# A change to a kernel

A Trainium2 kernel in raw Bass. Each change is traced through the code before it is run; then its result is given, and at the end why.

## The inputs

From the reference program:

~~~python
D_MODEL = 1024
BATCH = 1
SEQ = 256
DEPTH = 1
DEC_BATCH = 1
DEC_SEQ = 64
PAST_LEN = 128
CHUNK = 64
MIX_WIDTH = D_MODEL
SB_HEAD_DIM = 64
SB_WIDTH = MIX_WIDTH // 2
SB_HEADS = SB_WIDTH // SB_HEAD_DIM
ML_HEAD_DIM = 128
ML_WIDTH = MIX_WIDTH - SB_WIDTH
ML_HEADS = ML_WIDTH // ML_HEAD_DIM
CONV_W = 4
QBLK = 128
N_EXPERTS = 32
TOP_K = 4
D_FF = D_MODEL
SWIGLU_LIMIT = 7.0
SWIGLU_ALPHA = 1.702
MOE_BLK = 128
EPS = 1e-6
SPLITS = (SB_WIDTH, 2 * SB_WIDTH, 3 * SB_WIDTH, 3 * SB_WIDTH + 2 * ML_WIDTH,
          3 * SB_WIDTH + 3 * ML_WIDTH, 3 * SB_WIDTH + 3 * ML_WIDTH + 2 * ML_HEADS)
IN_COLS = 3 * SB_WIDTH + 4 * ML_WIDTH + 2 * ML_HEADS
kernel_name = "streaming_sb_mlstm_moe_adaln"
~~~

The reference program's inputs, by name, type and shape:

~~~text
x_prompt: float32 [1, 256, 1024]
x_sample: float32 [1, 64, 1024]
c_prompt: float32 [1, 1024]
c_sample: float32 [1, 1024]
cache_sb_k: float32 [1, 1, 128, 8, 64]
cache_sb_v: float32 [1, 1, 128, 8, 64]
state_conv: float32 [1, 1, 3, 1024]
state_mlstm_c: float32 [1, 1, 4, 128, 128]
state_mlstm_n: float32 [1, 1, 4, 128]
state_mlstm_m: float32 [1, 1, 4]
w_ada: float32 [1, 1024, 6144]
b_ada: float32 [1, 6144]
g_norm1: float32 [1, 1024]
w_in: float32 [1, 1024, 3592]
g_q: float32 [1, 64]
g_k: float32 [1, 64]
w_conv: float32 [1, 4, 1024]
b_conv: float32 [1, 1024]
b_gate: float32 [1, 8]
g_head: float32 [1, 128]
w_out: float32 [1, 1024, 1024]
g_norm2: float32 [1, 1024]
w_router: float32 [1, 1024, 32]
b_router: float32 [1, 32]
w_gu: float32 [1, 32, 1024, 2048]
b_gu: float32 [1, 32, 2048]
w_down: float32 [1, 32, 1024, 1024]
b_down: float32 [1, 32, 1024]
~~~

## The kernel

This version passes the check below. Parts that the changes do not touch are left out, as marked.

~~~python
from contextlib import ExitStack
import numpy as np
import concourse.bass as bass
from concourse import mybir
ALU = mybir.AluOpType
ACT = mybir.ActivationFunctionType
AX_X = mybir.AxisListType.X
F32 = mybir.dt.float32
BF16 = mybir.dt.bfloat16
U32 = mybir.dt.uint32
I32 = mybir.dt.int32
P = 128
D = 1024
KD = D // P
TP, TS = 256, 64
T = TP + TS
TILES = ((0, 128), (128, 128), (256, 64))
PAST = 128
SBH, SBD = 8, 64
MLH, MLD = 4, 128
CW = 4
RAWW = CW - 1 + TP + CW - 1 + TS
CONVW = RAWW - (CW - 1)
CS = TP + CW - 1
NE, TOPK = 32, 4
CAP = 96
SWIGLU_LIMIT, SWIGLU_ALPHA = 7.0, 1.702
CHC = 256
SLOTS = 12
ADA1, SBP, MLP, ADA2, WO = 8, 6, 8, 16, 4
PRE = ADA1 + SBP + MLP + ADA2 + WO
S0 = PRE % SLOTS
PASSES = -(-T // CAP)
A, C, B, E, DP = slice(0, 128), slice(128, 256), slice(256, 384), slice(384, 448), slice(448, 512)
AC, BE, ACBE = slice(0, 256), slice(256, 448), slice(0, 448)
SMALL = {}
_at = 0
for _n, _w in (("g1", 8), ("g2", 8), ("b_ada", 48), ("b_conv", 8), ("w_conv", 8 * CW), ("gq", 1), ("gk", 1), ("gh", 1),
               ("n0", MLH), ("cT", 16), ("m0b", MLH), ("b_router", NE), ("eps", 1), ("conv_past", 8 * 3),
               ("bgate", 2), ("m0c", 1), ("w_router", KD * NE)):
    SMALL[_n] = (_at, _at + _w)
    _at += _w
NSMALL = _at
CONST = {}
_at = 0
for _n, _w in (("ident", P), ("ones", P), ("tri", P), ("blk", P), ("mask_s", 448), ("mask_i", 448), ("sel", MLH * P),
               ("iota_e", NE), ("iota_c", CAP)):
    CONST[_n] = (_at, _at + _w)
    _at += _w
NCONST = _at
class Chain:
    def __init__(self, eng, sem):
        self.eng, self.sem, self.n = eng, sem, 0
    def step(self, ins):
        ins.then_inc(self.sem, 1)
        self.n = self.n + 1
    def wait(self):
        self.eng.wait_ge(self.sem, self.n)
    def __call__(self, ins):
        self.step(ins)
        self.wait()
def build(nc, xT, small, const, b_gu, b_down, kcT, vc, c0, c0T, w_ada, w_in, w_out, w_gu, w_down,
          yT, koT, voT, convo, co, no, mo):
    ctx = ExitStack()
    with ctx:
        def sb(name, shape, dt=F32):
            return ctx.enter_context(nc.sbuf_tensor(name, shape, dt))
        def sem(name):
            return ctx.enter_context(nc.semaphore(name))
        ring = sb("ring", [P, SLOTS, 8, CHC])
        csb = sb("csb", [P, NCONST])
        ssb = sb("ssb", [P, NSMALL])
        x = sb("x", [P, KD, T])
        h = sb("h", [P, KD, T])
        wgate = sb("wgate", [P, KD, 8])
        tiny = sb("tiny", [P, 400])
        WORK = 18760
        work = sb("work", [P, WORK])
        bank = [ctx.enter_context(nc.psum_tensor(f"bank{i}", [P, 512], F32)) for i in range(8)]
        def K(name):
            return csb[:, CONST[name][0]:CONST[name][1]]
        def Sm(name):
            return ssb[:, SMALL[name][0]:SMALL[name][1]]
        ident, ones, tri, blk = K("ident"), K("ones"), K("tri"), K("blk")
        mask_s, mask_i, iota_e, iota_c = K("mask_s"), K("mask_i"), K("iota_e"), K("iota_c")
        sel = K("sel").rearrange("p (h n) -> p h n", h=MLH)
        wrout = Sm("w_router").rearrange("p (k e) -> p k e", k=KD)
        eps = Sm("eps")
        def region(start):
            at = [start]
            def take(*dims, dt=F32):
                n = int(np.prod(dims))
                cols = n if dt == F32 else n // 2
                v = work[:, at[0]:at[0] + cols]
                at[0] += cols
                assert at[0] <= WORK, at[0]
                if dt != F32:
                    v = v.bitcast(dt)
                if len(dims) > 1:
                    names = "abcd"[:len(dims)]
                    v = v.rearrange(f"p ({' '.join(names)}) -> p {' '.join(names)}", **dict(zip(names, dims)))
                return v
            return take, at
        take, at = region(0)
        q = take(4, T)
        k = take(4, 384)
        vT = take(4, T)
        kc = take(4, PAST)
        vpast = take(512)
        vtok = take(3, 512)
        end_sb = at[0]
        raw = take(8, RAWW)
        y = take(8, CONVW)
        mo_g = take(4, T)
        mix = take(8, T)
        mvT = mix[:, 4:8, :]
        scr = take(6, 512)
        take2, at2 = region(0)
        mq = take2(4, T)
        mk = take2(4, 384)
        mvtok = take2(3, 512)
        mktok = take2(3, 512)
        assert at2[0] <= end_sb
        sgy = raw.rearrange("p a b -> p (a b)")[:, 0:8 * CONVW].rearrange("p (a b) -> p a b", a=8)
        take3, at3 = region(end_sb + 8 * RAWW)
        C0 = take3(MLH, P)
        C0T = take3(MLH, P)
        Cout = take3(2, MLH, P)
        hh = take3(T)
        assert at3[0] <= end_sb + 8 * RAWW + 8 * CONVW
        sq = mix
        take4, _ = region(0)
        h2p = take4(3, 3, D, dt=BF16)
        xg = take4(KD, CAP)
        act = take4(8, CAP)
        ub = take4(4, CAP)
        gc = take4(2, CAP)
        lc = take4(2, CAP)
        sg = take4(2, CAP)
        oT = take4(8, CAP)
        otok = take4(D)
        spread = take4(T)
        pick = take4(3, CAP, dt=BF16)
        wpick = take4(3, CAP)
        acc = take4(8, T)
        res = take4(2, 512)
        member = take4(3, NE)
        gate = take4(3, NE)
        rank = take4(3, NE)
        lg = take4(3, NE)
        bgu = take4(NE, 16)
        bdn = take4(NE, 8)
        tat = [0]
        def tn(*dims, dt=F32):
            n = int(np.prod(dims))
            v = tiny[:, tat[0]:tat[0] + n]
            tat[0] += n
            if dt != F32:
                v = v.bitcast(dt)
            if len(dims) > 1:
                names = "abcd"[:len(dims)]
                v = v.rearrange(f"p ({' '.join(names)}) -> p {' '.join(names)}", **dict(zip(names, dims)))
            return v
        cs = tn(KD, 2)
        mod = tn(48, 2)
        s1 = tn(KD, 2)
        s2 = tn(KD, 2)
        gqs = tn(1)
        gtok = tn(3, 8)
        acol = tn(3, MLH)
        nout = tn(2, MLH)
        mout = tn(2)
        top = tn(3, 8)
        topi = tn(3, 8, dt=U32)
        topf = tn(3, 8)
        negv = tn(3)
        rs4 = tn(3)
        cnt = tn(NE)
        cmax = tn(1)
        cmaxi = tn(1, dt=I32)
        rows = sb("rows", [P, 4, T])
        ld_small = sem("ld_small")
        ld_side = sem("ld_side")
        ld_bias = sem("ld_bias")
        ld_state = sem("ld_state")
        slot_full = [sem(f"slot_full{i}") for i in range(SLOTS)]
        v_chain, a_chain, g_chain = sem("v_chain"), sem("a_chain"), sem("g_chain")
        v_init = sem("v_init")
        csig = sem("csig")
        cs_ready = sem("cs_ready")
        xsq_ready = sem("xsq_ready")
        ss1_ps = sem("ss1_ps")
        rstd1_ready = sem("rstd1_ready")
        hs_ready = sem("hs_ready")
        h_ready = sem("h_ready")
        ada_used = sem("ada_used")
        mod1_ready = sem("mod1_ready")
        mod2_ready = sem("mod2_ready")
        proj_ps = sem("proj_ps")
        sq_ready = sem("sq_ready")
        proj_done = sem("proj_done")
        nss_ps = sem("nss_ps")
        nrs_ready = sem("nrs_ready")
        qk_ready = sem("qk_ready")
        vtr_ps = sem("vtr_ps")
        vtok_ready = sem("vtok_ready")
        gates_ps = sem("gates_ps")
        gtok_ready = sem("gtok_ready")
        grow_ps = sem("grow_ps")
        frow_ready = sem("frow_ready")
        flog_ready = sem("flog_ready")
        rows_ready = sem("rows_ready")
        conv_ready = sem("conv_ready")
        z_ps = sem("z_ps")
        l_ready = sem("l_ready")
        sp_ready = sem("sp_ready")
        spm_ready = sem("spm_ready")
        between_ps = sem("between_ps")
        t_ready = sem("t_ready")
        e_ready = sem("e_ready")
        a_ready = sem("a_ready")
        av_ps = sem("av_ps")
        av_done = sem("av_done")
        sgy_ready = sem("sgy_ready")
        mkq_ready = sem("mkq_ready")
        ktr_ps = sem("ktr_ps")
# ... lines 227 to 247 left out
        state_out = sem("state_out")
# ... lines 249 to 262 left out
        hi_ready = sem("hi_ready")
        r_ready = sem("r_ready")
# ... lines 265 to 291 left out
        conv_stored = sem("conv_stored")
        state_stored = sem("state_stored")
        y_stored = sem("y_stored")
        def tok(tt):
            return slice(TILES[tt][0], TILES[tt][0] + TILES[tt][1])
        SEQ = ((slice(0, TP), 0), (slice(TP, T), 1))
        def expert_chunks(e):
            gu = w_gu.rearrange("o e (k p) n -> (o e) p k n", p=P)
            dn = w_down.rearrange("o e (k p) n -> (o e) p k n", p=P)
            out = []
            for j in range(4):
                out.append(gu[e, :, :, j * CHC:(j + 1) * CHC])
                out.append(gu[e, :, :, D + j * CHC:D + (j + 1) * CHC])
            for j in range(4):
                out.append(dn[e, :, :, j * CHC:(j + 1) * CHC])
            return out
        def expert_turn(j):
            return (S0 + j) % SLOTS, (PRE + j) // SLOTS
        def used_before(n):
            if n < ADA1:
                return ada_used, n + 1
            n -= ADA1
            if n < SBP + MLP:
                return proj_ps, 2 * n + 2
            n -= SBP + MLP
            if n < ADA2:
                return ada_used, ADA1 + n + 1
            return xo_ps, 2 * (n - ADA2) + 2
        def used_expert(j, turn):
            if j < 8:
                return (gu_ps if j % 2 else glu_used), turn * 4 + (j // 2 + 1)
            return (dn_ps if j % 2 else dn_used), turn * 2 + ((j - 8) // 2 + 1)
# ... lines 324 to 342 left out
        def _(sp):
# ... lines 344 to 359 left out
            def load_expert(e, turn):
                for j, src in enumerate(expert_chunks(e)):
                    sp.wait_ge(*used_expert(j, turn - 1))
                    sp.dma_start(ring[:, expert_turn(j)[0]], src).then_inc(slot_full[expert_turn(j)[0]], 16)
# ... lines 364 to 377 left out
            sp.wait_ge(conv_stored, 16 * 2)
            sp.wait_ge(state_stored, 16 * 3)
        @block.tensor
        def _(pe):
            mm = nc.tensor.matmul
            used = [0]
            def chunk():
                n = used[0]
                pe.wait_ge(slot_full[n % SLOTS], 16 * (n // SLOTS + 1))
                used[0] += 1
                return ring[:, n % SLOTS]
# ... lines 389 to 394 left out
            def ada_tiles(n, dst, first):
                for c in range(n):
                    w = chunk()
                    for i in range(2):
                        t = 2 * (first + c) + i
                        for kk in range(KD):
                            last = mm(dst(t), w[:, kk, i * P:(i + 1) * P], cs[:, kk, :], start=kk == 0, stop=kk == KD - 1)
                    last.then_inc(ada_used, 1)
# ... lines 403 to 406 left out
            def proj():
                t = tile[0]
                if t % 2 == 0:
                    hold[0] = chunk()
                w = hold[0]
                if t >= 2:
                    pe.wait_ge(*((sq_ready, t - 1) if t < 10 else (proj_done, t - 9)))
                for kk in range(KD):
                    last = mm(bank[t % 2][:, 0:T], w[:, kk, (t % 2) * P:(t % 2 + 1) * P], h[:, kk, :], start=kk == 0, stop=kk == KD - 1)
                last.then_inc(proj_ps, 1)
                tile[0] += 1
            def nss(i):
                if i >= 2:
                    pe.wait_ge(nrs_ready, i - 1)
                pe.wait_ge(sq_ready, i + 1)
                mm(bank[6 + i % 2][:, 0:T], blk, scr[:, i % 2, 0:T], start=True, stop=True).then_inc(nss_ps, 1)
# ... lines 423 to 449 left out
            def z_of(hd):
                r0 = 64 * (hd % 2)
                r = slice(r0, r0 + 64)
                c = hd // 2
                zb = bank[2 + hd % 2]
                if hd >= 2:
                    pe.wait_ge(t_ready, hd - 1)
                mm(zb[:, AC], k[r, c, 0:128], q[r, c, 0:256], start=True, stop=True)
                mm(zb[:, B], k[r, c, 128:256], q[r, c, 128:256], start=True, stop=True)
                mm(zb[:, E], k[r, c, 256:384], q[r, c, 256:320], start=True, stop=True)
                mm(zb[:, DP], kc[r, c, :], q[r, c, 256:320], start=True, stop=True).then_inc(z_ps, 1)
            def between_of(hd):
                pe.wait_ge(spm_ready, hd + 1)
                if hd >= 2:
                    pe.wait_ge(t_ready, hd - 1)
                sp_ = scr[:, 3 * (hd % 2) + 1, :]
                bb = bank[4 + hd % 2]
                mm(bb[:, :], tri, sp_, start=True, stop=False)
                mm(bb[:, C], ones, sp_[:, B], start=False, stop=False)
                mm(bb[:, DP], ones, sp_[:, E], start=False, stop=True).then_inc(between_ps, 1)
# ... lines 470 to 513 left out
            def ml_scores(i):
                if i:
                    pe.wait_ge(w_ready, i)
                mm_ = mm(bank[3][:, 0:T], sel[0:MLH, i, :], rows[0:MLH, 1, :], start=True, stop=True)
                mm_.then_inc(mb_ps, 1)
                mm(bank[4][:, 0:T], sel[0:MLH, i, :], rows[0:MLH, 3, :], start=True, stop=True).then_inc(mt_ps, 1)
                if i:
                    pe.wait_ge(s_ready, i)
                mm(bank[2][:, AC], mk[:, i, 0:128], mq[:, i, 0:256], start=True, stop=True)
                mm(bank[2][:, B], mk[:, i, 128:256], mq[:, i, 128:256], start=True, stop=True)
                mm(bank[2][:, E], mk[:, i, 256:384], mq[:, i, 256:320], start=True, stop=True).then_inc(st_ps, 1)
            def ml_values(i):
                S_ = scr[:, 1, :]
# ... lines 527 to 551 left out
            def ml_norm(i):
                pe.wait_ge(hsq_ready, i + 1)
                if i:
                    pe.wait_ge(hrs_ready, i)
                mm(bank[7][:, 0:T], ones, scr[:, 5, 0:T], start=True, stop=True).then_inc(hss_ps, 1)
# ... lines 557 to 617 left out
            def weights(j, turn):
                slot, rounds = expert_turn(j)
                pe.wait_ge(slot_full[slot], (turn + (rounds + 1)) * 16)
                return ring[:, slot]
# ... lines 622 to 634 left out
            def down(turn, first):
                pe.wait_ge(act_ready, turn * 4 + 4)
                for m in range(4):
                    w = weights(8 + m, turn)
                    if m % 2 == 0 and not first:
                        pe.wait_ge(dn_ready, turn * 2 + (m // 2 - 1))
                    for i in range(2):
                        for kk in range(8):
                            c0_ = (2 * (m % 2) + i) * CAP
                            last = mm(bank[D0 + m // 2][:, c0_:c0_ + CAP], w[:, kk, i * P:(i + 1) * P], act[:, kk, :],
                                      start=kk == 0, stop=kk == 7)
                    last.then_inc(dn_ps if m % 2 else dn_used, 1)
            def back(turn):
                for half in range(2):
                    pe.wait_ge(dn_ready, turn * 2 + (half + 1))
                    pe.wait_ge(acc_ready, turn * 8 + 1)
                    for c in range(4):
                        last = nc.tensor.transpose(bank[R0 + half][0:CAP, c * P:(c + 1) * P], oT[:, half * 4 + c, :], ident)
                    last.then_inc(otr_ps, 1)
                pe.wait_ge(wpick_ready, turn * 3 + 3)
                for tt, (t0, n) in enumerate(TILES):
                    last = nc.tensor.transpose(bank[X0][0:CAP, t0:t0 + n], wpick[0:n, tt, :], ident[0:n, 0:n])
                last.then_inc(str_ps, 1)
            def scatter(half, turn):
                if half == 0:
                    pe.wait_ge(otok_ready, turn * 2 + 2)
                    pe.wait_ge(spread_ready, turn + 1)
                for c in range(half * 4, half * 4 + 4):
                    if c >= 2:
                        pe.wait_ge(acc_ready, turn * 8 + c)
                    mm(bank[R0 + c % 2][:, 0:T], otok[0:CAP, c * P:(c + 1) * P], spread[0:CAP, :], start=True, stop=True).then_inc(sc_ps, 1)
# ... lines 666 to 679 left out
            def finish(turn):
                back(turn)
                scatter(0, turn)
                scatter(1, turn)
            passes(pe, lambda turn, e, b: gather(turn), expert, finish)
        @block.scalar
        def _(act_):
# ... lines 687 to 689 left out
            def copy(out, in_):
                return fn(out, in_, ACT.Copy)
# ... lines 692 to 700 left out
            def rstd(out, ps, n, ready):
                chain(fn(out, ps, ACT.Ln, bias=eps, scale=1.0 / n))
                fn(out, out, ACT.Exp, scale=-0.5).then_inc(ready, 1)
# ... lines 704 to 725 left out
            def nrs(i):
                act_.wait_ge(nss_ps, i + 1)
                if i >= 2:
                    act_.wait_ge(qk_ready, i - 1)
                rstd(scr[:, 2 + i % 2, 0:T], bank[6 + i % 2][:, 0:T], SBD, nrs_ready)
# ... lines 731 to 769 left out
            with nc.allow_non_contiguous_dma(reason="one element per head"):
                act_.dma_start(mo, rows[0:MLH, 3, TP - 1:T:TS]).then_inc(state_stored, 16)
            for tt, (t0, n) in enumerate(TILES):
                act_.wait_ge(mvtr_ps, tt + 1)
                copy(mvtok[0:n, tt, :], bank[3 + tt][0:n, :]).then_inc(mvtok_ready, 1)
            def hrs(i):
                act_.wait_ge(hss_ps, i + 1)
                rstd(scr[:, 5, 0:T], bank[7][:, 0:T], MLD, hrs_ready)
# ... lines 778 to 788 left out
            act_.wait_ge(state_out, MLH)
            act_.dma_start(co.rearrange("s h v k -> v (s h) k"), Cout.rearrange("p s h k -> p (s h) k")).then_inc(state_stored, 16)
            act_.dma_start(no, nout.rearrange("p s h -> p (s h)")).then_inc(state_stored, 16)
            for kk in range(KD):
                act_.wait_ge(x1_ready, 2 * kk + 2)
# ... lines 794 to 812 left out
                act_.wait_ge(r_ready, i + 1)
                copy(h2p[0:n, 1, tt, hc], res[0:n, i % 2, :]).then_inc(mid_ready, 1)
            def gathered(turn):
                for half in range(2):
                    act_.wait_ge(gath_ps, turn * 2 + (half + 1))
                    copy(xg[:, half * 4:half * 4 + 4, :], bank[half][:, 0:4 * CAP].rearrange("p (c n) -> p c n", c=4)).then_inc(xg_ready, 1)
            def sigm(j, turn):
                act_.wait_ge(gc_ready, turn * 4 + (j + 1))
                fn(sg, gc, ACT.Sigmoid, scale=SWIGLU_ALPHA).then_inc(sg_ready, 1)
            def turned(turn):
                for half in range(2):
                    act_.wait_ge(otr_ps, turn * 2 + (half + 1))
                    copy(otok[0:CAP, half * 512:half * 512 + 512], bank[6 + half][0:CAP, :]).then_inc(otok_ready, 1)
                act_.wait_ge(str_ps, turn + 1)
                copy(spread[0:CAP, :], bank[0][0:CAP, 0:T]).then_inc(spread_ready, 1)
            def expert(turn, e, first, begins, ends):
                sigm(0, turn)
                if not begins:
                    turned(turn - 1)
                sigm(1, turn)
                sigm(2, turn)
                sigm(3, turn)
                if not ends:
                    gathered(turn + 1)
            passes(act_, lambda turn, e, b: gathered(turn), expert, turned)
        @block.vector
        def _(v):
            chain = Chain(v, v_chain)
            ts, tt_, stt, cp = nc.vector.tensor_scalar, nc.vector.tensor_tensor, nc.vector.scalar_tensor_tensor, nc.vector.tensor_copy
            v.wait_ge(ld_small, 16 * 4)
            nc.vector.memset(k[:, :, T:384], 0.0).then_inc(v_init, 1)
            nc.vector.memset(raw[:, :, 0:CW - 1], 0.0).then_inc(v_init, 1)
            cp(raw[:, :, CW - 1 + TP:CS + CW - 1], Sm("conv_past").rearrange("p (c w) -> p c w", c=8)).then_inc(v_init, 1)
            chain.step(ts(gqs, Sm("gq"), SBD ** -0.5, None, ALU.mult))
            nc.vector.memset(acol[64:128, 2, :], 0.0)
            v.wait_ge(csig, 1)
            tt_(cs, Sm("cT").rearrange("p (k s) -> p k s", k=KD), cs, ALU.mult).then_inc(cs_ready, 1)
            def mod_of(t0, t1, ps):
                return tt_(mod[:, t0:t1, :], ps[:, 2 * t0:2 * t1].rearrange("p (t s) -> p t s", s=2),
                           Sm("b_ada")[:, t0:t1].unsqueeze(2).broadcast_to([P, t1 - t0, 2]), ALU.add)
            def scaled(out, t0, g):
                return stt(out, mod[:, t0:t0 + KD, :], 1.0, Sm(g).unsqueeze(2).broadcast_to([P, KD, 2]), ALU.add, ALU.mult)
            v.wait_ge(ada_used, ADA1)
            mod_of(0, 16, bank[2]).then_inc(mod1_ready, 1)
            v.wait_ge(mod1_ready, 1)
            chain(scaled(s1, 8, "g1"))
            v.wait_ge(rstd1_ready, 1)
            for kk in range(KD):
                for cols, sq_ in SEQ:
                    stt(h[:, kk, cols], x[:, kk, cols], s1[:, kk, sq_:sq_ + 1], scr[:, 2, cols], ALU.mult, ALU.mult).then_inc(hs_ready, 1)
            for i in range(8):
                dst = q[:, i, :] if i < 4 else k[:, i - 4, 0:T]
                v.wait_ge(nrs_ready, i + 1)
                stt(dst, dst, gqs if i < 4 else Sm("gk"), scr[:, 2 + i % 2, 0:T], ALU.mult, ALU.mult).then_inc(qk_ready, 1)
            v.wait_ge(gates_ps, 1)
            cp(gtok[:, 0:2, :], bank[5][:, 0:16].rearrange("p (t g) -> p t g", t=2))
            cp(gtok[0:64, 2, :], bank[5][0:64, 16:24]).then_inc(gtok_ready, 1)
            for tt, (t0, n) in enumerate(TILES):
                v.wait_ge(vtr_ps, tt + 1)
                cp(vtok[0:n, tt, :], bank[2 + tt][0:n, :]).then_inc(vtok_ready, 1)
            v.wait_ge(grow_ps, 1)
            r4 = slice(0, MLH)
            chain.step(ts(rows[r4, 0, :], bank[6][r4, 0:T], Sm("bgate")[r4, 0:1], None, ALU.add))
            ts(rows[r4, 1, :], bank[7][r4, 0:T], Sm("bgate")[r4, 1:2], None, ALU.add).then_inc(frow_ready, 1)
            def gate_rows():
                v.wait_ge(flog_ready, 1)
                chain(stt(rows[r4, 1, :], rows[r4, 1, :], 0.0, rows[r4, 2, :], ALU.min, ALU.subtract))
                one = ones[r4, 0:1]
                for cols, sq_ in SEQ:
                    n = cols.stop - cols.start
                    chain.step(nc.vector.tensor_tensor_scan(rows[r4, 2, cols], one.broadcast_to([MLH, n]), rows[r4, 1, cols], 0.0, ALU.mult, ALU.add))
                chain.wait()
                chain(tt_(rows[r4, 0, :], rows[r4, 0, :], rows[r4, 2, :], ALU.subtract))
                for cols, sq_ in SEQ:
                    n = cols.stop - cols.start
                    chain.step(nc.vector.tensor_tensor_scan(rows[r4, 1, cols], one.broadcast_to([MLH, n]), rows[r4, 0, cols],
                                                            Sm("m0c")[r4, :] if sq_ else 0.0, ALU.mult, ALU.max))
                chain.wait()
                tt_(rows[r4, 3, :], rows[r4, 2, :], rows[r4, 1, :], ALU.add).then_inc(rows_ready, 1)
            def conv(j):
                wc = Sm("w_conv")[:, j * CW:(j + 1) * CW]
                v.wait_ge(proj_done, 5 + j)
                chain(ts(y[:, j, :], raw[:, j, 0:CONVW], wc[:, 0:1], Sm("b_conv")[:, j:j + 1], ALU.mult, ALU.add))
                for tap in range(1, CW):
                    ins = stt(y[:, j, :], raw[:, j, tap:tap + CONVW], wc[:, tap:tap + 1], y[:, j, :], ALU.mult, ALU.add)
                    if tap < CW - 1:
                        chain(ins)
                    else:
                        ins.then_inc(conv_ready, 1)
            for i in range(SBH + 2):
                if 1 <= i <= SBH:
                    v.wait_ge(between_ps, i)
                    t_ = scr[:, 3 * ((i - 1) % 2) + 2, :]
                    chain.wait()
                    tt_(t_, t_, bank[4 + (i - 1) % 2][:, :], ALU.subtract).then_inc(t_ready, 1)
                if i >= 3 and i % 2:
                    v.wait_ge(av_ps, i - 1)
                    cp(mix[:, (i - 3) // 2, :], bank[6][:, 0:T]).then_inc(av_done, 1)
                if i < SBH:
                    v.wait_ge(l_ready, i + 1)
                    b3 = 3 * (i % 2)
                    zb = bank[2 + i % 2][:, :]
                    stt(scr[:, b3 + 1, :], zb, 0.0, scr[:, b3, :], ALU.max, ALU.add).then_inc(sp_ready, 1)
                    if i >= 2:
                        v.wait_ge(av_ps, i - 1)
                    chain.step(stt(scr[:, b3 + 2, :], zb, 0.0, scr[:, b3, :], ALU.min, ALU.subtract))
                if 1 <= i <= 4:
                    conv(2 * i - 2)
                    conv(2 * i - 1)
                if i == 5:
                    gate_rows()
            v.wait_ge(sb_stored, 32)
            v.wait_ge(sgy_ready, 1)
            for cols, src in ((slice(0, TP), slice(0, TP)), (slice(TP, T), slice(CS, CONVW))):
                tt_(mq[:, :, cols], y[:, 0:4, src], sgy[:, 0:4, src], ALU.mult)
                stt(mk[:, :, cols], y[:, 4:8, src], MLD ** -0.5, sgy[:, 4:8, src], ALU.mult, ALU.mult)
            nc.vector.memset(mk[:, :, T:384], 0.0).then_inc(mkq_ready, 1)
            for tt, (t0, n) in enumerate(TILES):
                v.wait_ge(ktr_ps, tt + 1)
                cp(mktok[0:n, tt, :], bank[tt][0:n, :]).then_inc(ktok_ready, 1)
            v.wait_ge(acol_ps, 1)
            cp(acol[:, 0:2, :], bank[6][:, 0:8].rearrange("p (t h) -> p t h", t=2))
            cp(acol[0:64, 2, :], bank[6][0:64, 8:12]).then_inc(acol_ready, 1)
            v.wait_ge(acol_ready, 1)
            v.wait_ge(ld_state, 32)
            def ml_weights(i):
                Mb = bank[3]
                v.wait_ge(mb_ps, i + 1)
                ts(scr[:, 0, AC], Mb[:, 0:256], acol[:, 0, i:i + 1], 0.0, ALU.subtract, ALU.max)
                ts(scr[:, 0, B], Mb[:, 128:256], acol[:, 1, i:i + 1], 0.0, ALU.subtract, ALU.max)
                ts(scr[:, 0, E], Mb[:, 256:320], acol[:, 2, i:i + 1], 0.0, ALU.subtract, ALU.max).then_inc(wtmp_ready, 1)
                v.wait_ge(w_ready, i + 1)
                v.wait_ge(st_ps, i + 1)
                tt_(scr[:, 1, ACBE], bank[2][:, ACBE], scr[:, 0, ACBE], ALU.mult).then_inc(s_ready, 1)
                tt_(scr[:, 3, 0:64], mq[:, i, TP:T], scr[:, 3, 192:256], ALU.mult)
                ts(scr[:, 3, 64:192], ones, Sm("n0")[:, i:i + 1], None, ALU.mult).then_inc(qw_ready, 1)
                hc = slice(i * P, (i + 1) * P)
                ts(scr[:, 2, 0:128], mktok[:, 0, hc], scr[:, 0, 255:256], None, ALU.mult)
                ts(scr[:, 2, 128:256], mktok[:, 1, hc], scr[:, 0, 383:384], None, ALU.mult)
                ts(scr[0:64, 2, 256:384], mktok[0:64, 2, hc], scr[0:64, 0, 447:448], None, ALU.mult).then_inc(kw_ready, 1)
            def ml_out(i):
                v.wait_ge(hrs_ready, i + 1)
                chain(tt_(hh, hh, scr[:, 5, 0:T], ALU.mult))
                stt(mix[:, 4 + i, :], hh, Sm("gh"), mo_g[:, i, :], ALU.mult, ALU.mult).then_inc(mix_ready, 1)
            def ml_hidden(i):
                v.wait_ge(num_ps, i + 1)
                den = scr[:, 4, 0:T]
                chain(tt_(den, bank[6][:, 0:T], den, ALU.max))
                chain(stt(den, bank[6][:, 0:T], -1.0, den, ALU.mult, ALU.max))
                chain(nc.vector.reciprocal(den, den))
                tt_(hh, bank[5][:, 0:T], den, ALU.mult).then_inc(hd_ready, 1)
                v.wait_ge(hd_ready, i + 1)
                v.wait_ge(state_ps, i + 1)
                dec = scr[:, 3, 255:256]
                cp(Cout[:, 0, i, :], bank[1][:, 0:128])
                stt(Cout[:, 1, i, :], C0[:, i, :], dec, bank[1][:, 128:256], ALU.mult, ALU.add)
                cp(nout[:, 0, i:i + 1], bank[1][:, 256:257])
                stt(nout[:, 1, i:i + 1], Sm("n0")[:, i:i + 1], dec, bank[1][:, 257:258], ALU.mult, ALU.add).then_inc(state_out, 1)
            for i in range(MLH + 1):
                if i < MLH:
                    ml_weights(i)
                if i:
                    ml_out(i - 1)
                if i < MLH:
                    ml_hidden(i)
            v.wait_ge(ada_used, ADA1 + ADA2)
            mod_of(16, 48, bank[0]).then_inc(mod2_ready, 1)
            v.wait_ge(mod2_ready, 1)
            chain(scaled(s2, 32, "g2"))
            for t in range(8):
                v.wait_ge(xo_ps, t + 1)
                for cols, sq_ in SEQ:
                    stt(x[:, t, cols], bank[4 + t % 2][:, cols], mod[:, 16 + t, sq_:sq_ + 1], x[:, t, cols], ALU.mult, ALU.add).then_inc(x1_ready, 1)
            v.wait_ge(rstd2_ready, 1)
            v.wait_ge(x1_ready, 16)
            for kk in range(KD):
                for cols, sq_ in SEQ:
                    stt(h[:, kk, cols], x[:, kk, cols], s2[:, kk, sq_:sq_ + 1], scr[:, 2, cols], ALU.mult, ALU.mult).then_inc(hs2_ready, 1)
            nc.vector.memset(lg[64:128, 2, :], 0.0)
            v.wait_ge(logit_ps, 1)
            br = Sm("b_router")
            tt_(lg[:, 0:2, :], bank[6][:, 0:64].rearrange("p (t e) -> p t e", t=2), br.unsqueeze(1).broadcast_to([P, 2, NE]), ALU.add)
            chain(tt_(lg[0:64, 2, :], bank[6][0:64, 64:96], br[0:64, :], ALU.add))
            for tt in range(3):
                chain.step(nc.vector.max(top[:, tt, :], lg[:, tt, :]))
            chain.wait()
            for tt in range(3):
                chain.step(nc.vector.max_index(topi[:, tt, :], top[:, tt, :], lg[:, tt, :]))
            chain.wait()
            cp(topf, topi)
            ts(negv, top[:, :, 0], -1.0, None, ALU.mult).then_inc(top_ready, 1)
            v.wait_ge(top_ready, 1)
            for i in range(TOPK):
                for tt in range(3):
                    if i == 0:
                        chain.step(ts(member[:, tt, :], iota_e, topf[:, tt, 0:1], None, ALU.is_equal))
                    else:
                        chain.step(stt(member[:, tt, :], iota_e, topf[:, tt, i:i + 1], member[:, tt, :], ALU.is_equal, ALU.add))
                chain.wait()
            nc.vector.memset(member[64:128, 2, :], 0.0).then_inc(member_ready, 1)
            for i in range(6):
                tt, half = i // 2, i % 2
                n = TILES[tt][1]
                hc = slice(half * 512, half * 512 + 512)
                v.wait_ge(hi_ready, i + 1)
                tt_(res[0:n, i % 2, :], bank[i % 2][0:n, :], h2p[0:n, 0, tt, hc], ALU.subtract).then_inc(r_ready, 1)
                v.wait_ge(mid_ready, i + 1)
                tt_(h2p[0:n, 2, tt, hc], res[0:n, i % 2, :], h2p[0:n, 1, tt, hc], ALU.subtract).then_inc(lo_ready, 1)
            v.wait_ge(member_ready, 1)
            v.wait_ge(ex_ready, 3)
            chain(tt_(gate[:], gate[:], member[:], ALU.mult))
            chain(nc.vector.reduce_sum(rs4, gate[:], AX_X))
            chain(ts(rs4, rs4, 0.5, None, ALU.max))
            chain(nc.vector.reciprocal(rs4, rs4))
            chain(tt_(gate[:], gate[:], rs4.unsqueeze(2).broadcast_to([P, 3, NE]), ALU.mult))
            v.wait_ge(rank_ps, 1)
            chain(stt(rank[:], bank[5][:, 0:96].rearrange("p (t e) -> p t e", t=3), 1.0, member[:], ALU.add, ALU.mult))
            chain(ts(rank[:], rank[:], -1.0, None, ALU.add))
            chain(nc.vector.reduce_max(cmax, bank[5][:, 96:128], AX_X))
            cp(cmaxi, cmax).then_inc(cnt_ready, 1)
            v.wait_ge(state_stored, 16 * 3)
            v.wait_ge(x1_ready, 16)
            nc.vector.memset(acc, 0.0).then_inc(acc_ready, 1)
            def picks(turn, e):
                for tt, (t0, n) in enumerate(TILES):
                    ts(pick[0:n, tt, :], iota_c[0:n], rank[0:n, tt, bass.ds(e, 1)], None, ALU.is_equal).then_inc(pick_ready, 1)
            def wpicks(turn, e):
                for tt, (t0, n) in enumerate(TILES):
                    ts(wpick[0:n, tt, :], iota_c[0:n], rank[0:n, tt, bass.ds(e, 1)], gate[0:n, tt, bass.ds(e, 1)],
                           ALU.is_equal, ALU.mult).then_inc(wpick_ready, 1)
            def glu(j, turn, e):
                v.wait_ge(gu_ps, turn * 4 + (j + 1))
                bias = bgu[:, bass.ds(e, 1), 4 * j:4 * j + 4].rearrange("p a b -> p (a b)").unsqueeze(2).broadcast_to([P, 4, CAP])
                tt_(ub, bank[2 + j % 2][:, 0:4 * CAP].rearrange("p (c n) -> p c n", c=4), bias, ALU.add).then_inc(u_ready, 1)
                v.wait_ge(u_ready, turn * 4 + (j + 1))
                ts(gc, ub[:, 0:2, :], SWIGLU_LIMIT, None, ALU.min).then_inc(gc_ready, 1)
                ts(lc, ub[:, 2:4, :], SWIGLU_LIMIT, -SWIGLU_LIMIT, ALU.min, ALU.max).then_inc(lc_ready, 1)
                v.wait_ge(lc_ready, turn * 4 + (j + 1))
                stt(lc, lc, 1.0, gc, ALU.add, ALU.mult).then_inc(gl_ready, 1)
                v.wait_ge(gl_ready, turn * 4 + (j + 1))
                v.wait_ge(sg_ready, turn * 4 + (j + 1))
                tt_(act[:, 2 * j:2 * j + 2, :], lc, sg, ALU.mult).then_inc(act_ready, 1)
            def add(half, turn):
                v.wait_ge(acc_ready, turn * 8 + 1)
                for c in range(half * 4, half * 4 + 4):
                    v.wait_ge(sc_ps, turn * 8 + (c + 1))
                    tt_(acc[:, c, :], bank[6 + c % 2][:, 0:T], acc[:, c, :], ALU.add).then_inc(acc_ready, 1)
            def start(turn, e, b):
                if not isinstance(b, int):
                    ts(rank[:], rank[:], float(-CAP), None, ALU.add).then_inc(rank_moved, 1)
                    v.wait_ge(rank_moved, b)
                picks(turn, e)
            def expert(turn, e, first, begins, ends):
                glu(0, turn, e)
                if not ends:
                    picks(turn + 1, e + 1)
                glu(1, turn, e)
                wpicks(turn, e)
                if not begins:
                    add(0, turn - 1)
                glu(2, turn, e)
                if not begins:
                    add(1, turn - 1)
                glu(3, turn, e)
                for half in range(2):
                    v.wait_ge(dn_ps, turn * 2 + (half + 1))
                    bias = bdn[:, bass.ds(e, 1), 4 * half:4 * half + 4].rearrange("p a b -> p (a b)").unsqueeze(2).broadcast_to([P, 4, CAP])
                    tt_(oT[:, 4 * half:4 * half + 4, :], bank[4 + half][:, 0:4 * CAP].rearrange("p (c n) -> p c n", c=4), bias, ALU.add).then_inc(dn_ready, 1)
            def finish(turn):
                add(0, turn)
                add(1, turn)
            v.wait_ge(ld_bias, 32)
            passes(v, start, expert, finish)
            nc.vector.memset(cmax, 0.0).then_inc(acc_closed, 1)
            v.wait_ge(acc_closed, 1)
            for kk in range(KD):
                for cols, sq_ in SEQ:
                    stt(h[:, kk, cols], acc[:, kk, cols], mod[:, 40 + kk, sq_:sq_ + 1], x[:, kk, cols], ALU.mult, ALU.add).then_inc(y_ready, 1)
        @block.gpsimd
        def _(g):
            g.wait_ge(ld_small, 64)
            def masked(buf, mask, ready):
                nc.gpsimd.tensor_tensor(scr[:, buf, A], scr[:, buf, A], mask[:, A], ALU.mult)
                nc.gpsimd.tensor_tensor(scr[:, buf, BE], scr[:, buf, BE], mask[:, BE], ALU.mult).then_inc(ready, 1)
            for i in range(SBH + 1):
                if i:
                    g.wait_ge(e_ready, i)
                    masked(3 * ((i - 1) % 2) + 2, mask_s, a_ready)
                if i < SBH:
                    g.wait_ge(sp_ready, i + 1)
                    masked(3 * (i % 2) + 1, mask_s, spm_ready)
            for i in range(MLH):
                g.wait_ge(s_ready, i + 1)
                masked(1, mask_i, sm_ready)
_OUTS = (("yT", (D, T)), ("koT", (512, T)), ("voT", (512, T)), ("convo", (D, 2, 3)), ("co", (2, MLH, P, P)),
         ("no", (P, 2 * MLH)), ("mo", (MLH, 2)))
def constants():
    c = np.zeros((P, NCONST), np.float32)
    def put(name, a):
        c[:a.shape[0], CONST[name][0]:CONST[name][0] + a.shape[1]] = a
    i = np.arange(P)
    put("ident", np.eye(P, dtype=np.float32))
    put("ones", np.ones((P, P), np.float32))
    put("tri", (i[:, None] > i[None, :]).astype(np.float32))
    put("blk", (i[:, None] // SBD == i[None, :] // SBD).astype(np.float32))
    for name, before in (("mask_s", i[:, None] < i[None, :]), ("mask_i", i[:, None] <= i[None, :])):
        m = np.zeros((P, 448), np.float32)
        m[:, A] = before
        m[:, C] = 1
        m[:, B] = before
        m[:64, E] = before[:64, :64]
        put(name, m)
    sel = np.zeros((MLH, MLH, P), np.float32)
    for j in range(MLH):
        sel[j, j] = 1
    put("sel", sel.reshape(MLH, MLH * P))
    put("iota_e", np.tile(np.arange(NE, dtype=np.float32), (P, 1)))
    put("iota_c", np.tile(np.arange(CAP, dtype=np.float32), (P, 1)))
    return c
def kernel(x_prompt, x_sample, c_prompt, c_sample, cache_sb_k, cache_sb_v, state_conv, state_mlstm_c,
           state_mlstm_n, state_mlstm_m, w_ada, b_ada, g_norm1, w_in, g_q, g_k, w_conv, b_conv, b_gate,
           g_head, w_out, g_norm2, w_router, b_router, w_gu, b_gu, w_down, b_down):
    import concourse.bacc as bacc
    from concourse.bass_utils import run_bass_kernel_spmd
    def A_(a):
        return np.asarray(a)
    small = np.zeros((P, NSMALL), np.float32)
    def put(name, a):
        a = np.asarray(a)
        small[:a.shape[0], SMALL[name][0]:SMALL[name][0] + a.shape[1]] = a
    put("g1", A_(g_norm1)[0].reshape(KD, P).T)
    put("g2", A_(g_norm2)[0].reshape(KD, P).T)
    put("b_ada", A_(b_ada)[0].reshape(48, P).T)
    put("b_conv", A_(b_conv)[0].reshape(8, P).T)
    put("w_conv", A_(w_conv)[0].reshape(CW, 8, P).transpose(2, 1, 0).reshape(P, 8 * CW))
    put("gq", np.tile(A_(g_q)[0], 2)[:, None])
    put("gk", np.tile(A_(g_k)[0], 2)[:, None])
    put("gh", A_(g_head)[0][:, None])
    put("n0", A_(state_mlstm_n)[0, 0].T)
    put("cT", np.stack([A_(c_prompt)[0].reshape(KD, P), A_(c_sample)[0].reshape(KD, P)], -1).transpose(1, 0, 2).reshape(P, 16))
    put("m0b", np.tile(A_(state_mlstm_m)[0, 0][None, :], (P, 1)))
    put("m0c", A_(state_mlstm_m)[0, 0][:, None])
    put("b_router", np.tile(A_(b_router)[0][None, :], (P, 1)))
    put("eps", np.full((P, 1), 1e-6, np.float32))
    put("conv_past", A_(state_conv)[0, 0].reshape(3, 8, P).transpose(2, 1, 0).reshape(P, 24))
    put("bgate", A_(b_gate)[0].reshape(2, MLH).T)
    put("w_router", A_(w_router)[0].reshape(KD, P, NE).transpose(1, 0, 2).reshape(P, KD * NE))
    c0_ = A_(state_mlstm_c)[0, 0]
    arrays = {
        "xT": np.concatenate([A_(x_prompt)[0], A_(x_sample)[0]], 0).T,
        "small": small,
        "const": constants(),
        "b_gu": A_(b_gu)[0].reshape(NE, 2, 4, 2, P).transpose(4, 0, 2, 1, 3).reshape(P, NE, 16),
        "b_down": A_(b_down)[0].reshape(NE, 8, P).transpose(2, 0, 1),
        "kcT": A_(cache_sb_k)[0, 0].reshape(PAST, 512).T,
        "vc": A_(cache_sb_v)[0, 0].reshape(PAST, 512),
        "c0": c0_.transpose(1, 0, 2),
        "c0T": c0_.transpose(2, 0, 1),
        "w_ada": A_(w_ada), "w_in": A_(w_in), "w_out": A_(w_out), "w_gu": A_(w_gu), "w_down": A_(w_down),
    }
    arrays = {n: np.ascontiguousarray(a) for n, a in arrays.items()}
    nc = bacc.Bacc("TRN2", target_bir_lowering=False, num_devices=1)
    args = [nc.dram_tensor(n, a.shape, mybir.dt.from_np(a.dtype), kind="ExternalInput").ap() for n, a in arrays.items()]
    args += [nc.dram_tensor(n, shape, F32, kind="ExternalOutput").ap() for n, shape in _OUTS]
    build(nc, *args)
    r = run_bass_kernel_spmd(nc, [arrays], core_ids=[0]).results[0]
    y = np.ascontiguousarray(r["yT"].T)
    kk = np.ascontiguousarray(r["koT"].T).reshape(T, SBH, SBD)
    vv = np.ascontiguousarray(r["voT"].T).reshape(T, SBH, SBD)
    cv = r["convo"].transpose(1, 2, 0)
    n = r["no"].reshape(P, 2, MLH).transpose(1, 2, 0)
    m = r["mo"].T
    def out(a):
        return np.ascontiguousarray(a)[None, None]
    return (y[None, :TP], y[None, TP:], out(kk[:TP]), out(vv[:TP]), out(cv[0]), out(r["co"][0]), out(n[0]), out(m[0]),
            out(kk[TP:]), out(vv[TP:]), out(cv[1]), out(r["co"][1]), out(n[1]), out(m[1]))
~~~

## The check

Each version is built for the chip and then run in the instruction-level simulator with its race detector on. The run must end, and the outputs must be finite and agree with the reference within bounds. A version can fail by a data race, a semaphore race, a deadlock, NaN or inf, wrong values, a read of memory that it has not written, or a refusal by the build. The simulator fills memory that was never written with NaN and refuses most reads of bytes that still belong to an earlier tile.

## Change 1, to the kernel above

~~~diff
--- before.py
+++ after.py
@@ -23,7 +23,7 @@
 CONVW = RAWW - (CW - 1)
 CS = TP + CW - 1
 NE, TOPK = 32, 4
-CAP = 96
+CAP = 72
 SWIGLU_LIMIT, SWIGLU_ALPHA = 7.0, 1.702
 CHC = 256
 SLOTS = 12
@@ -1010,6 +1010,7 @@
                         chain.step(stt(member[:, tt, :], iota_e, topf[:, tt, i:i + 1], member[:, tt, :], ALU.is_equal, ALU.add))
                 chain.wait()
             nc.vector.memset(member[64:128, 2, :], 0.0).then_inc(member_ready, 1)
+            v.wait_ge(state_stored, 16 * 3)
             for i in range(6):
                 tt, half = i // 2, i % 2
                 n = TILES[tt][1]
@@ -1030,7 +1031,6 @@
             chain(ts(rank[:], rank[:], -1.0, None, ALU.add))
             chain(nc.vector.reduce_max(cmax, bank[5][:, 96:128], AX_X))
             cp(cmaxi, cmax).then_inc(cnt_ready, 1)
-            v.wait_ge(state_stored, 16 * 3)
             v.wait_ge(x1_ready, 16)
             nc.vector.memset(acc, 0.0).then_inc(acc_ready, 1)
             def picks(turn, e):
~~~

### Trace

1. The hunks, in order.
 - `CAP = 96` becomes 72. This touches `iota_c`, `PASSES`, every `take4` view holding CAP, the bank columns `c*CAP`, the partition slices `[0:CAP]`, and the rank shift.
 - `v.wait_ge(state_stored, 16 * 3)` is added on Vector after the `member_ready` memset, ahead of the six `res` steps.
 - The same wait is deleted before the `acc` memset.

2. Lower layout of `work`: `end_sb` is 1280+1536+1280+512+512+1536 = 6656. `raw` ends at 9264, `y` at 11848, `mo_g` at 13128, `mix` at 15688 and `scr` at 18760, equal to WORK. In `take3`, C0 is 9264-9776, C0T ends at 10288, Cout at 11312 and hh at 11632.

3. New `take4` ends: h2p 4608, xg 5184, act 5760, ub 6048, gc 6192, lc 6336, sg 6480, oT 7056, otok 8080, spread 8400, pick 8508, wpick 8724, acc 11284, res 12308, member 12404, gate 12500, rank 12596, lg 12692, bgu 13204, bdn 13460. The old ends were acc 12208, res 13232 and bdn 14384. Everything shrinks, so space holds. `pick` holds 216 bf16 values, exactly 108 columns.

4. Does `res` now meet an outgoing DMA? `res` 11284-12308 covers the last 28 columns of Cout, which the `co` DMA reads. The first write is `tt_(res[0:n, i % 2, :], ...)`, after the moved wait. Three DMAs (`mo`, `co`, `no`) each add 16 to `state_stored`, and 48 needs all of them complete. Per the Trainium skill's DMA page, the full increment means the data has landed. That closes the overlap.

5. Does anything write Cout bytes before the moved wait? The Vector writes in between are lg, top, topf, negv and member. lg and member lie at 12308 or above, and the top family is in `tiny`. ACT writes h2p below 4608 and gate above 12404. None reaches 10288-11312.

6. Is the `acc` memset still ordered? It comes later on the same Vector queue, behind the earlier wait. acc 8724-11284 also covers the end of sgy, C0 and C0T. sgy's last printed reader is Vector's own `mq`/`mk` step, after `sgy_ready`. C0 is read by Vector in `ml_hidden`. C0T's use in `ml_values` is left out, but the x1 steps wait for `xo_ps`, behind the mLSTM matmuls on PE.

7. `res` also covers hh, the y tail and part of mo_g. hh's square feeds `hsq_ready`, then `hss_ps`, then `hrs_ready`, for which `ml_out` waits. ACT's read of y precedes `sgy_ready`. mo_g is last read by Vector in `ml_out`. All of these precede the router phase.

8. bgu and bdn move to 12692-13460: the mo_g tail, sq row 0, and 12 columns of row 1. They formerly lay at 13616-14384, in sq rows 1 to 3. The load itself is left out. Could the new rows be busy later than the old ones? The norm and output projection take rows in rising order, so a wait protecting row 3 also follows rows 0 and 1, and mo_g's last read comes before `mix_ready`. No printed line opens a race here.

9. Could the earlier wait deadlock? ACT issues `mo`, then `co` and `no` after `state_out` reaches 4, ahead of its `x1_ready` loop. Vector made those four increments in `ml_hidden`. Nothing ACT needs before issuing depends on `r_ready`. It drains.

10. Shapes at 72: `4 * CAP` = 288 columns, within a 512-column bank. `down` uses `c0_` 0, 72, 144 and 216, ending at 288. `back` transposes [128,72] into partitions 0:72, and ACT copies `[0:CAP]` of those. `scatter` contracts over 72 partitions, every one written through `otok` and `spread`. `spread` has 320 columns from the three tiles. All start partitions are 0, so operands are legal.

11. Passes: `PASSES` goes from ceil(320/96) = 4 to ceil(320/72) = 5, covering 360 ranks. `start` adds `float(-CAP)` for each later pass, and `iota_c` runs 0..71, so pass two takes ranks 72-143. The average load is 1280/32 = 40 per expert. A load above 72 needs a second pass. `passes` is left out; the printed thresholds scale with `turn`, not with CAP.

12. Lower buffers: xg through wpick lie over retired q/k/mktok/raw bytes. `sb_stored` 32 was awaited before mq, and the conv output must leave raw before sgy overwrites it. ACT and Vector write them only in the expert phase.

13. Forecast: a pass. The riskiest new access is `res` over Cout's last 28 columns, closed by the moved `v.wait_ge(state_stored, 16 * 3)`. Residual risk sits in the unseen `passes` and bias-load lines.

Verdict before the run: it passes the check (chance of passing: 87 in 100).

### Result

The version passed the check.

## Why change 1 passed

A near version failed with a data race:

~~~text
RaceCondition: Single-core race (core 0)
WRITE(work) without proper synchronization with prior op READ(work) that updates state_stored to 32, but this WRITE only waited on state_stored >= 0. The prior op is SDMA packets on HWDGE queue of Activation (qActDynamicHW) engines 0,1,2,3,4,5,6,7,8,9,10,11,12,13,14,15 (#13 on engine 0).
Prior Instruction I-4046 : ACT DMACopy wait:S[state_out]>=4 out=[dt.float32@co_set:[[128, 128], [16384, 8], [1, 128]]] in=[dt.float32@work_set+10288:[[18760, 128], [128, 8], [1, 128]]] queue=qActDynamicHW mode=Copy oob_is_err=True cce_op=AluOpType.bypass single_packet=False ant_dge_precooked=True  update:S[state_stored]+=16
[cut]
~~~

From that version to this one:

~~~diff
--- before.py
+++ after.py
@@ -1011,4 +1011,5 @@
                 chain.wait()
             nc.vector.memset(member[64:128, 2, :], 0.0).then_inc(member_ready, 1)
+            v.wait_ge(state_stored, 16 * 3)
             for i in range(6):
                 tt, half = i // 2, i % 2
@@ -1031,5 +1032,4 @@
             chain(nc.vector.reduce_max(cmax, bank[5][:, 96:128], AX_X))
             cp(cmaxi, cmax).then_inc(cnt_ready, 1)
-            v.wait_ge(state_stored, 16 * 3)
             v.wait_ge(x1_ready, 16)
             nc.vector.memset(acc, 0.0).then_inc(acc_ready, 1)
~~~

`CAP = 72` shrinks the buffers ahead of `acc`, so `res` starts at column 11284 of `work` instead of 12208. `Cout` occupies 10288 to 11312, so `res` half 0 now covers its last 28 columns. At CAP 96 only `acc` (9648 to 12208) covered Cout, and the wait before the `acc` memset was enough.

ACT's DMA of `Cout` to `co` may still be reading when Vector reaches `tt_(res[0:n, i % 2, :], ...)`. In this version `v.wait_ge(state_stored, 16 * 3)` stands before that loop. The `mo`, `co` and `no` DMAs add 16 each, so 48 requires all three to be complete. The Trainium skill's DMA page gives the rule that only the full increment means all data has landed. The `acc` memset stays later on the same queue, so the earlier wait covers it too.

The near version differs only in the place of this wait. Its message names the read at `work_set+10288`, the `co` DMA that brings `state_stored` to 32, and a WRITE that "only waited on state_stored >= 0". The writing instruction is cut; it is likely the first `res` subtraction, since the `acc` memset still had its wait. The ordering rule for this pair comes from the code's semaphore and the message.

The trace in hindsight. The forecast was right. Step 4 decided it: 28 shared columns, closed by the moved wait.

Step 5 is incomplete: "The Vector writes in between are lg, top, topf, negv and member" omits `mod`, `s2`, `x`, `h` and `topi`. All of these lie outside `work`. It also omits `hh` and `mix`, which `ml_out(3)` writes after the last `state_out` increment; they lie in `work` from column 11312 up, outside `Cout`. Its conclusion stands. Step 12 is false in "retired q/k/mktok/raw bytes": xg starts at 4608, while q and k end at 2816. Those buffers cover vpast, vtok, mktok (4352 to 5888) and raw.

Steps such as 5, 6, 7, 8, 9, 11 and 12 leaned on left-out lines; step 8's "rising order" was a guess. The passing run settles the bias placement, the drain and the pass loop for the simulator's inputs. Behaviour on a chip was not run.

To carry over. When a size constant moves views packed in one shared buffer, recompute every view's range and check that the wait for an outgoing DMA precedes the first write that now overlaps its source, not just the write it used to guard.
